# A change to a kernel

A Trainium2 kernel in raw Bass. Each change is traced through the code before it is run; then its result is given, and at the end why.

## The inputs

From the reference program:

~~~python
D_MODEL = 1024
BATCH = 1
SEQ = 256
DEPTH = 1
N_MEM = 256
EPS = 1e-5
NEG = -1e30
BIG = 1e30
N_HEADS_A = 8
N_KV_A = 2
HG_A = N_HEADS_A // N_KV_A
DH_A = 64
CMP_BLOCK = 32
CMP_STRIDE = 16
SUB_PER_CMP = CMP_BLOCK // CMP_STRIDE
SLC_BLOCK = 64
SUB_PER_SLC = SLC_BLOCK // CMP_STRIDE
N_SEL = 16
WINDOW = 512
PHI_HIDDEN = 128
Q_BLOCK = 64
N_HEADS_B = 4
DH_B = 128
CONV_K = 4
CHUNK = 64
NSA_Q = N_HEADS_A * DH_A
NSA_KV = N_KV_A * DH_A
NSA_GATES = 3 * N_HEADS_A
M_INNER = N_HEADS_B * DH_B
IN_COLS = NSA_Q + 6 * NSA_KV + NSA_GATES + 2 * M_INNER + 2 * N_HEADS_B + 2 * D_MODEL
N_HEADS_X = 4
DH_X = D_MODEL // N_HEADS_X
N_EXPERTS = 32
TOP_K = 4
D_FF = D_MODEL
SWIGLU_LIMIT = 7.0
SWIGLU_ALPHA = 1.702
MOE_BLOCK = 256
kernel_name = 'hybrid_nsa_mlstm_moe_block'
~~~

The reference program's inputs, by name, type and shape:

~~~text
x: float32 [1, 256, 1024]
mem: float32 [1, 256, 1024]
g_mix: float32 [1, 1024]
w_in: float32 [1, 1024, 4384]
pe_cmp_k: float32 [1, 32, 64]
pe_cmp_v: float32 [1, 32, 64]
w_phi1_k: float32 [1, 2048, 128]
w_phi2_k: float32 [1, 128, 64]
w_phi1_v: float32 [1, 2048, 128]
w_phi2_v: float32 [1, 128, 64]
w_conv: float32 [1, 4, 512]
b_conv: float32 [1, 512]
w_q_m: float32 [1, 4, 128, 128]
w_k_m: float32 [1, 4, 128, 128]
w_v_m: float32 [1, 4, 128, 128]
b_i: float32 [1, 4]
b_f: float32 [1, 4]
mh_gain: float32 [1, 512]
skip_m: float32 [1, 512]
w_up_a: float32 [1, 512, 1024]
w_up_b: float32 [1, 512, 1024]
w_o_mix: float32 [1, 1024, 1024]
g_x: float32 [1, 1024]
g_mem: float32 [1, 1024]
w_q_x: float32 [1, 1024, 1024]
w_k_x: float32 [1, 1024, 1024]
w_v_x: float32 [1, 1024, 1024]
w_o_x: float32 [1, 1024, 1024]
g_ffn: float32 [1, 1024]
w_router: float32 [1, 1024, 32]
b_router: float32 [1, 32]
w_gu: float32 [1, 32, 1024, 2048]
b_gu: float32 [1, 32, 2048]
w_down: float32 [1, 32, 1024, 1024]
b_down: float32 [1, 32, 1024]
g_final: float32 [1024]
~~~

## The kernel

This version passes the check below. Parts that the changes do not touch are left out, as marked.

~~~python
from contextlib import ExitStack
import concourse.bass as bass
from concourse import mybir
F32 = mybir.dt.float32
I32 = mybir.dt.int32
ALU = mybir.AluOpType
ACT = mybir.ActivationFunctionType
AX = mybir.AxisListType
P = 128
T = 256
TT = T // P
D = 1024
C = D // P
EPS = 1e-5
NEG = -1e30
HA, DA = 8, 64
PAIRS = HA // 2
CMP_BLOCK, CMP_STRIDE = 32, 16
NCMP = T // CMP_STRIDE - 1
CW = 16
HM, DM = 4, 128
HX = 4
NE, TOPK = 32, 4
SLOTS = 64
MORE = T // SLOTS - 1
NBLK = NE + T * TOPK // SLOTS - 1
BCOL = 48
# ... lines 28 to 34 left out
GW = XM0 - KW0
GCOL = GW + 2 * HM
R_MIX, R_X, R_MEM, R_FFN, R_BC, R_WC, R_GAIN, R_SKIP, R_PEK, R_PEV = 0, 8, 16, 24, 32, 36, 52, 56, 64, 96
SLOT_N = 6
SLOT_W = 4096
PIECES = ["q", "kcvs", "kwg", "xm", "phik", "phiv", "op", "ga0", "ga1", "gb0", "gb1",
          "kx0", "kx1", "vx0", "vx1", "ua", "ub", "om0", "om1", "qx0", "qx1", "ox0", "ox1"]
LAST_USE = {"q": "q1", "kcvs": "ksvs", "kwg": "if", "xm": "xm1", "phik": "cmpB", "phiv": "cmpB", "op": "op1",
# ... lines 43 to 45 left out
DMAS = {"kwg": 2, "phik": 2, "phiv": 2}
EXPERT_PIECES = ["gu0", "gu1", "gu2", "gu3", "dn0", "dn1"]
HEADS = 3
FILL = [("ga", n) for n in range(4)] + [("gb", n) for n in range(4)] + \
       [("kx", n) for n in range(4)] + [("vx", n) for n in range(4)]
def filler_names(step):
    return [f"{k}{n}" for k, n in FILL[2 * step:2 * step + 2]]
# ... lines 53 to 81 left out
BANKS = 8
ROUTING = [("rt", 4), ("slot", 5), ("pos", 7), ("cnt", 6), ("rank", 7), ("meta", 6), ("blk", 7)]
def placed_groups():
    at, uses = {}, [0] * BANKS
    for name, b in [(name, i % BANKS) for i, name in enumerate(group_order())] + ROUTING:
        at[name] = (b, uses[b])
        uses[b] += 1
    return at
AT = placed_groups()
YB = 0
GBK, UBK, XBK, ZBK = 4, 5, 6, 7
def program(nc, A, out):
    ctx = ExitStack()
    with ctx:
        def sb(name, shape, dt=F32):
            return ctx.enter_context(nc.sbuf_tensor(name, shape, dt))
        def sem(name):
            return ctx.enter_context(nc.semaphore(name))
        ps = ctx.enter_context(nc.psum_tensor("ps", [P, BANKS, 512], F32))
        ring = sb("ring", [P, SLOT_N, SLOT_W])
# ... lines 102 to 104 left out
        r_tp, r_hT = r_odd[1][:, 0:2 * HM * T], r_odd[1][:, 2 * HM * T:SLOT_W]
# ... lines 106 to 130 left out
        small_at = [0]
        def small(n):
            small_at[0] += n
            assert small_at[0] <= 512
            return sm[:, small_at[0] - n:small_at[0]]
        ss, msq, std, rstd = small(8), small(8), small(8), small(8)
# ... lines 137 to 147 left out
        cst = small(16)
        den = small(4)
        hsum = small(8)
        hst = small(8)
        brow = small(NE)
        cst2 = small(16)
        lnm = small(8)
        warm = small(1)
        nmaxx, rsumx, rinvx, rs16 = small(8), small(8), small(8), small(2)
        iota_p = small(2)
        gain2 = small(C)
        x_tok = r_x[:].rearrange("p (t d) -> p t d", t=TT)
        pT = r_x[:].rearrange("p (b k n) -> p b k n", b=2, k=2)
        mem_tok = r_mem.rearrange("p (t d) -> p t d", t=TT)
        vx = mem_tok
        xs = r_xs.rearrange("p (t d) -> p t d", t=TT)
        mqk = r_xs.rearrange("p (h k t) -> p h k t", h=HM, k=2)
        hT = r_hT.rearrange("p (c t) -> p c t", c=C)
        memT = r_memT[:].rearrange("p (c t) -> p c t", c=C)
        oxT = memT
# ... lines 168 to 224 left out
        gfin = r_xmc[:, 0:D]
# ... lines 226 to 233 left out
        y_slot = r_kx[:, 1024:1536]
# ... lines 235 to 237 left out
        loaded = [sem(f"loaded{i}") for i in range(SLOT_N)]
        freed = [sem(f"freed{i}") for i in range(SLOT_N)]
# ... lines 240 to 260 left out
        hn_ready, merged_ready = sem("hn_ready"), sem("merged_ready")
        cx_max, cx_inv, cx_prob = sem("cx_max"), sem("cx_inv"), sem("cx_prob")
        r_top, r_exp, r_gate = sem("r_top"), sem("r_exp"), sem("r_gate")
        r_ovf, r_sel = sem("r_ovf"), sem("r_sel")
        place_ready, placeg_ready = sem("place_ready"), sem("placeg_ready")
        gathered, xg_ready = sem("gathered"), sem("xg_ready")
        g_limited, sig_done, h_ready = sem("g_limited"), sem("sig_done"), sem("h_ready")
        cur_ready, ht_done, hT_ready, g_chain = sem("cur_ready"), sem("ht_done"), sem("hT_ready"), sem("g_chain")
        pt_done, scat_ready = sem("pt_done"), sem("scat_ready")
        yslot_ready, scattered = sem("yslot_ready"), sem("scattered")
        fin_sq, fin_v, fin_std = sem("fin_sq"), sem("fin_v"), sem("fin_std")
        out_ready, out_sem = sem("out_ready"), sem("out_sem")
        slot_of, need = {}, {}
        dmas = [0] * SLOT_N
        for n, name in enumerate(PIECES):
            s = n % SLOT_N
            dmas[s] += DMAS.get(name, 1)
            slot_of[name], need[name] = s, 16 * dmas[s]
        eslot = {name: (len(PIECES) + j) % SLOT_N for j, name in enumerate(EXPERT_PIECES)}
        def bank(name):
            return ps[:, AT[name][0], :]
        def drained_of(eng, name):
            b, turn = AT[name]
            eng.wait_ge(drained[b], turn + 1)
        def filled_of(eng, name):
            b, turn = AT[name]
            eng.wait_ge(filled[b], turn + 1)
        def is_block(i, n):
            return isinstance(i, int) and i == n
        def wslot(name, rows_, width):
            return ring[:, slot_of[name], 0:rows_ * width].rearrange("p (c n) -> p c n", c=rows_)
        w_in = A["w_in"][0].rearrange("(c p) n -> p c n", p=P)
        def cols(w, a, b):
            return w[0].rearrange("(c p) n -> p c n", p=P)[:, :, a:b]
        gu_dram = A["w_gu"].rearrange("l e (j p k) n -> (l e) j p k n", k=2, p=P)
        dn_dram = A["w_down"].rearrange("l e (j p k) n -> (l e) j p k n", k=4, p=P)
# ... lines 297 to 299 left out
        def _(sp):
            sp.dma_start(gmix, A["g_mix"][0].rearrange("(c p) -> c p", p=P)).then_inc(gmix_loaded, 16)
            x_dram = A["x"][0].rearrange("(t p) d -> p t d", p=P)
            for t in range(TT):
                sp.dma_start(x_tok[:, t], x_dram[:, t]).then_inc(x_loaded, 16)
            def piece(name):
                s = slot_of[name]
# ... lines 307 to 336 left out
                for dst, src in pairs:
                    sp.dma_start(dst, src).then_inc(loaded[s], 16)
            piece("q")
            m_dram = A["mem"][0].rearrange("(t p) d -> p t d", p=P)
# ... lines 341 to 363 left out
            def expert_piece(e, j):
                name = EXPERT_PIECES[j]
                s = eslot[name]
                if j < 4:
                    dst, src = ring[:, s].rearrange("p (k n) -> p k n", k=2), gu_dram[e, j]
                else:
                    dst, src = ring[:, s].rearrange("p (k n) -> p k n", k=4), dn_dram[e, j - 4]
                sp.dma_start(dst, src).then_inc(loaded[s], 16)
            def first_block(part):
                for j in part:
                    filled_of(sp, LAST_USE[PIECES[len(PIECES) + j - SLOT_N]])
                    expert_piece(0, j)
            def odd_half(e, j, k):
                sp.dma_start(odd_slot[j][:, k], gu_dram[e, j][:, k]).then_inc(odd_loaded[j], 16)
            def odd_heads(p):
                for j in range(HEADS):
                    sp.wait_ge(odd_freed[j], p)
                    sp.dma_start(odd_slot[j], gu_dram[p * 2 + 1, j]).then_inc(odd_loaded[j], 16)
            def even_heads(p):
                for j in range(HEADS):
                    sp.wait_ge(freed[eslot[EXPERT_PIECES[j]]], p)
                    expert_piece(p * 2, j)
            def others(i):
                for j in range(HEADS, 6):
                    sp.wait_ge(freed[eslot[EXPERT_PIECES[j]]], i)
                    expert_piece(i, j)
            first_block(range(2))
# ... lines 391 to 405 left out
            for p in (1, 2):
                odd_heads(p)
                others(p * 2)
                even_heads(p + 1)
                others(p * 2 + 1)
            with sp.Fori(3, NE // 2 - 1) as p:
                others(p * 2)
                odd_heads(p)
                others(p * 2 + 1)
                even_heads(p + 1)
            others(NE - 2)
            odd_heads(NE // 2 - 1)
            others(NE - 1)
            drained_of(sp, "meta")
            nblk = sp.value_load(cnt_i[0:1, 0:1], min_val=NE, max_val=NBLK)
            with sp.If(nblk > NE):
                with sp.Fori(NE, nblk) as i:
                    e = sp.value_load(cnt_i[0:1, bass.ds(i - (NE - 1), 1)], min_val=0, max_val=NE - 1)
                    for j in range(6):
                        sp.wait_ge(freed[eslot[EXPERT_PIECES[j]]], i - NE // 2 if j < HEADS else i)
                        expert_piece(e, j)
            for t in range(TT):
                sp.wait_ge(out_ready, t + 1)
                sp.dma_start(out[0, t * P:(t + 1) * P], x_tok[:, t]).then_inc(out_sem, 16)
            sp.wait_ge(out_sem, 16 * TT)
        @block.gpsimd
        def _(pool):
            count = [0]
            def link(ins):
                count[0] += 1
                ins.then_inc(p_chain, 1)
                pool.wait_ge(p_chain, count[0])
            pool.memset(vrow[:], 0.0).then_inc(vrow_clear, 1)
            pool.memset(hid_rows, 0.0)
            link(pool.memset(ident[:], 0.0))
            pool.memset(ones[:], 1.0)
            pool.memset(sm[:], 0.0)
            pool.memset(cnt_i[:], 0)
            pool.memset(mv[:], 1.0)
            pool.memset(pcmp[:], 0.0)
            pool.memset(causal[:], 0.0)
            link(pool.affine_select(out=ident[:], in_=ident[:], compare_op=ALU.not_equal, fill=1.0, base=0,
                                    pattern=[[-1, P]], channel_multiplier=1))
            pool.affine_select(out=causal[:, P:T], in_=causal[:, P:T], compare_op=ALU.is_ge, fill=NEG, base=0,
                               pattern=[[-1, P]], channel_multiplier=1)
            pool.affine_select(out=upper[:], in_=ones[:, 0:P], compare_op=ALU.is_ge, fill=0.0, base=0,
                               pattern=[[1, P]], channel_multiplier=-1)
            for t in range(TT):
                pool.affine_select(out=rmaskc[:, t], in_=rmaskc[:, t], compare_op=ALU.is_ge, fill=NEG,
                                   base=P * t - (CMP_BLOCK - 1), pattern=[[-CMP_STRIDE, CW]], channel_multiplier=1)
                last = pool.affine_select(out=mmaskc[:, t], in_=ones[:, 0:CW], compare_op=ALU.is_ge, fill=0.0,
                                          base=P * t - (CMP_BLOCK - 1), pattern=[[-CMP_STRIDE, CW]],
                                          channel_multiplier=1)
            last.then_inc(consts, 1)
            filled_of(pool, "pv3")
            pool.dma_start(x_tok, A["x"][0].rearrange("(t p) d -> p t d", p=P)).then_inc(x_again, 16)
            filled_of(pool, "om1_1")
            for q in range(4):
                pool.dma_start(bgu_rows[q * NE:(q + 1) * NE, :], A["b_gu"][0][:, q * 512:(q + 1) * 512])\
                    .then_inc(late_loaded, 16)
            pool.dma_start(bdn_rows, A["b_down"][0]).then_inc(late_loaded, 16)
            pool.dma_start(gain2.rearrange("p (j k) -> p j k", k=2), A["g_ffn"][0].rearrange("(j p k) -> p j k", p=P, k=2))\
                .then_inc(late_loaded, 16)
            filled_of(pool, "sx3")
            filled_of(pool, "pt1")
            pool.dma_start(wr, A["w_router"][0].rearrange("(c p) e -> p c e", p=P)).then_inc(wr_loaded, 16)
            pool.iota(idx16, pattern=[[1, 16]], base=0, channel_multiplier=0, allow_small_or_imprecise_dtypes=True)
            pool.iota(eidx, pattern=[[0, 2]], base=0, channel_multiplier=1, allow_small_or_imprecise_dtypes=True)
            pool.iota(iota_s, pattern=[[0, 2], [1, SLOTS]], base=0, channel_multiplier=0, allow_small_or_imprecise_dtypes=True)
            link(pool.memset(blksel4, 0.0))
            pool.memset(blkoff, 0.0)
            for q in range(4):
                link(pool.affine_select(out=blksel4[:, 0:NE], in_=blksel4[:, 0:NE], compare_op=ALU.not_equal, fill=1.0,
                                        base=-q * NE, pattern=[[-1, NE]], channel_multiplier=1))
            pool.affine_select(out=strict, in_=ones[:], compare_op=ALU.is_gt, fill=0.0, base=0,
                               pattern=[[1, T]], channel_multiplier=-1).then_inc(consts, 1)
            pool.wait_ge(odd_freed[2], NE // 2)
            pool.dma_start(gfin, A["g_final"].rearrange("(a d) -> a d", a=1).partition_broadcast(P))\
                .then_inc(gfin_loaded, 16)
        @block.scalar
        def _(act):
            count = [0]
            def link(ins):
                count[0] += 1
                ins.then_inc(a_chain, 1)
                act.wait_ge(a_chain, count[0])
            def squares(n, name, src, prefix=None):
                for t in range(TT):
                    if prefix:
                        drained_of(act, f"{prefix}0_{t}")
                        drained_of(act, f"{prefix}1_{t}")
                    nc.scalar.activation(junk[name][:, t * D:(t + 1) * D], src[:, t], ACT.Square,
                                         accum_out=ss[:, 2 * n + t:2 * n + t + 1]).then_inc(sq_done, 1)
                act.wait_ge(msq_ready, n + 1)
                nc.scalar.activation(std[:, 2 * n:2 * n + 2], msq[:, 2 * n:2 * n + 2], ACT.Sqrt).then_inc(std_ready, 1)
            def gained(name, dst, g0, n):
                filled_of(act, name)
                b, _ = AT[name]
                for j in range(2):
                    last = nc.scalar.activation(dst[:, 2 * n + j], bank(name)[:, j * T:(j + 1) * T], ACT.Copy,
                                                scale=vT[:, g0 + 2 * n + j:g0 + 2 * n + j + 1])
                last.then_inc(drained[b], 1)
            def copy(name, dst, src, func=ACT.Copy, **kw):
                filled_of(act, name)
                nc.scalar.activation(dst, src, func, **kw).then_inc(drained[AT[name][0]], 1)
            def square_root_table():
                nc.scalar.activation(warm, warm, ACT.Sqrt)
            act.wait_ge(consts, 1)
# ... lines 514 to 532 left out
            nc.scalar.activation(gates[:].rearrange("p t h b -> p (t h b)"),
                                 gates[:].rearrange("p t h b -> p (t h b)"), ACT.Tanh, scale=0.5).then_inc(gate_e, 1)
            copy("xm0", xm[:, 0:2], bank("xm0").rearrange("p (c t) -> p c t", c=2))
            act.wait_ge(fabs_ready, 1)
            link(nc.scalar.activation(rows[:, 3], rows[:, 2], ACT.Exp, scale=-1.0))
            nc.scalar.activation(rows[:, 3], rows[:, 3], ACT.Ln, bias=1.0).then_inc(softp_ready, 1)
            act.wait_ge(conv_ready, 1)
            nc.scalar.activation(r_xc, r_tmp, ACT.Tanh, scale=0.5).then_inc(silu_e, 1)
            drained_of(act, "vec")
            gained("te0", memT, R_MEM, 0)
            gained("te2", memT, R_MEM, 2)
            copy("op0", so[:, 0], bank("op0"), ACT.Tanh, scale=0.5)
            act.wait_ge(gelu_in, 1)
            nc.scalar.activation(hid2, hid2, ACT.Tanh, scale=0.7978845608028654).then_inc(gelu_e, 1)
            copy("op1", so[:, 1], bank("op1"), ACT.Tanh, scale=0.5)
            act.wait_ge(cm_in, 1)
            nc.scalar.activation(pcmp[:], pcmp[:], ACT.Exp).then_inc(cm_e, 1)
            drained_of(act, "mt")
            nc.scalar.activation(emcol, cmcol[:, 1], ACT.Exp, scale=-1.0).then_inc(em_done, 1)
            def filler(name):
                kind, n = name[:2], int(name[2])
                if kind == "ga":
                    copy(name, sga[:, 2 * n:2 * n + 2], bank(name).rearrange("p (c t) -> p c t", c=2),
                         ACT.Tanh, scale=0.5)
                elif kind == "gb":
                    copy(name, sgb[:, 2 * n:2 * n + 2], bank(name).rearrange("p (c t) -> p c t", c=2),
                         ACT.Tanh, scale=0.5)
                elif kind == "kx":
                    copy(name, kx[:, 2 * n:2 * n + 2], bank(name).rearrange("p (c t) -> p c t", c=2))
            for h in range(HA + 1):
# ... lines 563 to 580 left out
                if h == 1:
                    for m in range(HM):
                        filled_of(act, f"mq{m}")
                        nc.scalar.activation(mqk[:, m, 0], bank(f"mq{m}")[:, 0:T], ACT.Copy)
                        nc.scalar.activation(mqk[:, m, 1], bank(f"mq{m}")[:, T:2 * T], ACT.Copy,
                                             scale=float(DM) ** -0.5).then_inc(drained[AT[f"mq{m}"][0]], 1)
                if 2 <= h <= 5:
                    m = h - 2
                    drained_of(act, f"mb{m}")
                    nc.scalar.activation(r_dm[:, (m % 2) * 512:(m % 2) * 512 + 384],
                                         r_dm[:, (m % 2) * 512:(m % 2) * 512 + 384], ACT.Exp,
                                         scale=-1.0).then_inc(dm_e, 1)
                if h == 7:
                    act.wait_ge(var_ready, 1)
                    nc.scalar.activation(hst, lnm, ACT.Sqrt).then_inc(lstd_ready, 1)
                if h >= 2 and h % 2 == 0:
                    c = h // 2 - 1
# ... lines 598 to 605 left out
            def cross_exp(h):
                act.wait_ge(cx_max, h + 1)
                for t in range(TT):
                    j = 2 * (h % 2) + t
                    last = nc.scalar.activation(px[h // 2][:, j], bank(f"sx{h}")[:, t * T:(t + 1) * T], ACT.Exp,
                                                bias=nmaxx[:, 2 * h + t:2 * h + t + 1], scale=rs16[:, t:t + 1],
                                                accum_out=rsumx[:, 2 * h + t:2 * h + t + 1])
                last.then_inc(drained[AT[f"sx{h}"][0]], 1)
            def cross_scale(h):
                act.wait_ge(cx_inv, h + 1)
                for t in range(TT):
                    j = 2 * (h % 2) + t
                    last = nc.scalar.activation(px[h // 2][:, j], px[h // 2][:, j], ACT.Copy,
                                                scale=rinvx[:, 2 * h + t:2 * h + t + 1])
                last.then_inc(cx_prob, 1)
            def cross_out(h):
                copy(f"ox{h}", oxT[:, 2 * h:2 * h + 2], bank(f"ox{h}").rearrange("p (c t) -> p c t", c=2))
# ... lines 623 to 631 left out
            cross_scale(3)
            for h in range(HX):
                cross_out(h)
            square_root_table()
            squares(3, "ffn", x_tok, "ro")
            act.wait_ge(r_top, 1)
            for t in range(TT):
                last = nc.scalar.activation(gexp[:, t], lg[:, t], ACT.Exp, bias=negtop[:, t:t + 1])
            last.then_inc(r_exp, 1)
            def block_steps(i):
                act.wait_ge(g_limited, i + 1)
                nc.scalar.activation(sig, gact, ACT.Sigmoid, scale=1.702).then_inc(sig_done, 1)
                act.wait_ge(pt_done, i + 1)
                nc.scalar.activation(scat, ps[:, GBK, 0:T], ACT.Copy).then_inc(scat_ready, 1)
                act.wait_ge(freed[eslot["dn1"]], i + 1)
                nc.scalar.activation(y_slot, ps[:, ZBK, :], ACT.Copy).then_inc(yslot_ready, 1)
            block_steps(0)
            with act.Fori(1, NE) as i:
                block_steps(i)
            drained_of(act, "meta")
            nblk = act.value_load(cnt_i[0:1, 0:1], min_val=NE, max_val=NBLK)
            with act.If(nblk > NE):
                with act.Fori(NE, nblk) as i:
                    block_steps(i)
            square_root_table()
            act.wait_ge(scattered, nblk)
            for t in range(TT):
                nc.scalar.activation(r_hT[:, t * D:(t + 1) * D],
                                     ps[:, YB + 2 * t:YB + 2 * t + 2, :].rearrange("p b n -> p (b n)"), ACT.Square,
                                     accum_out=ss[:, t:t + 1]).then_inc(fin_sq, 1)
            act.wait_ge(fin_v, 1)
            nc.scalar.activation(std[:, 0:2], msq[:, 0:2], ACT.Sqrt).then_inc(fin_std, 1)
        @block.tensor
        def _(pe):
            mm = nc.tensor.matmul
            def begin(name):
                b, turn = AT[name]
                if turn:
                    pe.wait_ge(drained[b], turn)
                return ps[:, b, :]
            def end(name, ins):
                ins.then_inc(filled[AT[name][0]], 1)
            def weights(name):
                pe.wait_ge(loaded[slot_of[name]], need[name])
            def transpose4(name, src, n):
                o = begin(name)
                for j in range(2):
                    for t in range(TT):
                        last = nc.tensor.transpose(o[:, j * T + t * P:j * T + t * P + P],
                                                   src[:, t, (2 * n + j) * P:(2 * n + j + 1) * P], ident[:])
                end(name, last)
            def feature_group(name, ws, src, kk=C, ready=None):
                o = begin(name)
                for j, w in enumerate(ws):
                    for k in range(kk):
                        if ready and j == 0:
                            ready(k)
                        last = mm(o[:, j * T:(j + 1) * T], w(k), src[:, k, :], start=(k == 0), stop=(k == kk - 1))
                return last
            def token_part(o, w, n, src, t, ready=None):
                for k in range(C):
                    if ready:
                        ready(k)
                    last = mm(o, src[:, k, t * P:(t + 1) * P], w[:, k, 0:n], start=(k == 0), stop=(k == C - 1))
                return last
            def stationary(w, j):
                return lambda k: w[:, k, j * P:(j + 1) * P]
            def chunks_of(prefix):
                return lambda k: drained_of(pe, f"{prefix}{k // 2}")
# ... lines 701 to 920 left out
            def token_group(prefix, piece_name, src, n, t, ready):
                weights(f"{piece_name}{n}")
                name = f"{prefix}{n}_{t}"
                end(name, token_part(begin(name), wslot(f"{piece_name}{n}", C, 512), 512, src, t, ready))
# ... lines 925 to 938 left out
            def cross_query(n):
                weights(f"qx{n // 2}")
                w = wslot(f"qx{n // 2}", C, 512)
                j = 2 * (n % 2)
                end(f"qx{n}", feature_group(f"qx{n}", [stationary(w, j), stationary(w, j + 1)], hT,
                                            ready=chunks_of("tx")))
            def cross_scores(h):
                drained_of(pe, f"qx{h}")
                o = begin(f"sx{h}")
                for t in range(TT):
                    for k in range(2):
                        last = mm(o[:, t * T:(t + 1) * T], qx[:, 2 * h + k, t * P:(t + 1) * P], kx[:, 2 * h + k],
                                  start=(k == 0), stop=(k == 1))
                end(f"sx{h}", last)
            def cross_turn(h):
                pe.wait_ge(cx_prob, h + 1)
                o = begin(f"pt{h}")
                for mt in range(2):
                    for t in range(TT):
                        last = nc.tensor.transpose(o[:, mt * T + t * P:mt * T + t * P + P],
                                                   px[h // 2][:, 2 * (h % 2) + t, mt * P:(mt + 1) * P], ident[:])
                end(f"pt{h}", last)
            def cross_values(h):
                drained_of(pe, f"pt{h}")
                o = begin(f"ox{h}")
                for k in range(2):
                    for mt in range(2):
                        last = mm(o[:, k * T:(k + 1) * T], vx[:, mt, (2 * h + k) * P:(2 * h + k + 1) * P],
                                  pxT[:, h % 2, mt], start=(mt == 0), stop=(mt == 1))
                end(f"ox{h}", last)
# ... lines 969 to 1002 left out
            def gather_half(buf, q):
                for c in range(4):
                    for t in range(TT):
                        last = mm(ps[:, buf, c * P:(c + 1) * P], x_rows[:, t, 2 * q + c // 2, c % 2],
                                  place[:, t], start=(t == 0), stop=(t == 1))
                last.then_inc(gathered, 1)
            def gather_late():
                for c in range(C):
                    for t in range(TT):
                        last = mm(ps[:, XBK, c * SLOTS:(c + 1) * SLOTS], x_rows[:, t, c // 2, c % 2],
                                  place[:, t, 0:SLOTS], start=(t == 0), stop=(t == 1))
                last.then_inc(gathered, 1)
            def scatter():
                for t in range(TT):
                    for n in range(2):
                        half = slice(n * SLOTS, (n + 1) * SLOTS)
                        last = mm(ps[:, YB + 2 * t + n, :], scat[half, t * P:(t + 1) * P], y_slot[half, :],
                                  start=False, stop=False, skip_group_check=True)
                last.then_inc(scattered, 1)
            def halves(bk, stationary_, moving, start, stop):
                for n in range(2):
                    last = mm(ps[n * SLOTS:(n + 1) * SLOTS, bk, :], stationary_, moving(n), start=start, stop=stop,
                              skip_group_check=True)
                return last
            def slots_by_expert():
                o = begin("pos")
                mm(o[0:NE, 0:T], mask[:, 0], strict, start=True, stop=False)
                mm(o[0:NE, P:T], mask[:, 1], strict[:, 0:P], start=False, stop=True)
                for t in range(TT):
                    last = mm(o[0:NE, T + t * P:T + t * P + P], mask[:, t], ident[:], start=True, stop=True)
                end("pos", last)
            def gates_and_counts():
                o = begin("cnt")
                for t in range(TT):
                    mm(o[0:NE, t * P:(t + 1) * P], gate[:, t], ident[:], start=True, stop=True)
                for t in range(TT):
                    last = mm(o[0:NE, T:T + 1], mask[:, t], ones[:, 0:1], start=(t == 0), stop=(t == 1))
                end("cnt", last)
            def further_ranks():
                pe.wait_ge(r_ovf, 1)
                o = begin("rank")
                mm(o[0:NE, 0:MORE], strict[0:NE, 0:NE], ovf, start=True, stop=False)
                end("rank", mm(o[0:NE, 0:MORE], ones[0:NE, 0:NE], ovs, start=False, stop=True))
            def further_tables():
                pe.wait_ge(r_sel, 1)
                o = begin("meta")
                mm(o[0:1, 0:16], eidx[0:NE, 0:1], blksel[:, more], start=True, stop=True)
                end("meta", mm(o[0:1, 16:16 + MORE], ones[0:NE, 0:1], ovf, start=True, stop=True))
                o = begin("blk")
                for t in range(TT):
                    mm(o[:, t * 16:(t + 1) * 16], posT[:, t * P:(t + 1) * P], blksel[:, more], start=True, stop=False)
                    mm(o[:, t * 16:(t + 1) * 16], ones[0:NE, 0:P], blkoff[:, more], start=False, stop=True)
                    last = mm(o[:, (2 + t) * 16:(3 + t) * 16], gateT[:, t * P:(t + 1) * P], blksel[:, more],
                              start=True, stop=True)
                end("blk", last)
            def down_biases():
                drained_of(pe, "cnt")
                for t in range(TT):
                    for n in range(2):
                        mm(ps[:, YB + 2 * t + n, :], gateT[:, t * P:(t + 1) * P], bdn_rows[:, n * 512:(n + 1) * 512],
                           start=False, stop=False, skip_group_check=True)
            def piece_rows(j, uses, odd):
                if odd and j < HEADS:
                    pe.wait_ge(odd_loaded[j], uses * 16 + 32)
                    return lambda k, a: odd_slot[j][:, k, a:a + 512]
                s = eslot[EXPERT_PIECES[j]]
                pe.wait_ge(loaded[s], uses * 16 + (16 * dmas[s] + 16))
                w = ring[:, s].rearrange("p (k n) -> p k n", k=2 if j < 4 else 4)
                return lambda k, a: w[:, k, a:a + 512]
            def biases():
                for b in range(2):
                    for n in range(2):
                        q = 2 * b + n
                        mm(ps[n * SLOTS:(n + 1) * SLOTS, GBK + b, :], cur[q * NE:(q + 1) * NE, :],
                           bgu_rows[q * NE:(q + 1) * NE, :], start=True, stop=False, skip_group_check=True)
            def gate_up(xs_, i, heads_used, odd, after):
                for j in range(4):
                    w = piece_rows(j, heads_used if j < HEADS else i, odd)
                    for k in range(2):
                        kk = 2 * j + k
                        for b in range(2):
                            last = halves(GBK + b, xs_(kk), lambda n: w(k, b * D + n * 512), False, kk == 7)
                    last.then_inc(odd_freed[j] if odd and j < HEADS else freed[eslot[EXPERT_PIECES[j]]], 1)
                    after(j)
            def turn_places():
                for t in range(TT):
                    last = nc.tensor.transpose(ps[:, GBK, t * P:(t + 1) * P], placeg[:, t], ident[:])
                last.then_inc(pt_done, 1)
            def turn_hidden():
                for c in range(4):
                    last = nc.tensor.transpose(ps[:, ZBK, c * P:(c + 1) * P], hact_rows[:, c], ident[:])
                last.then_inc(ht_done, 1)
            def down(i, odd):
                for j in range(2):
                    w = piece_rows(4 + j, i, odd)
                    for k in range(4):
                        last = halves(ZBK, hactT[:, k, j], lambda n: w(k, n * 512), j == 0 and k == 0,
                                      j == 1 and k == 3)
                    last.then_inc(freed[eslot[EXPERT_PIECES[4 + j]]], 1)
            def tables(j):
                if j == 0:
                    slots_by_expert()
                    gates_and_counts()
                elif j == 1:
                    further_ranks()
                elif j == 2:
                    further_tables()
                else:
                    down_biases()
                    drained_of(pe, "blk")
                    drained_of(pe, "meta")
            def expert_block(i, pair, buf, odd, with_tables=False):
                pe.wait_ge(xg_ready, pair * 2 + 2)
                if with_tables:
                    pe.wait_ge(yslot_ready, i)
                gate_up(lambda kk: xg[:, buf, kk, odd * SLOTS:(odd + 1) * SLOTS], i, pair, odd,
                        tables if with_tables else lambda j: None)
                if not is_block(i, 0):
                    pe.wait_ge(yslot_ready, i)
                    pe.wait_ge(scat_ready, i)
                    scatter()
# ... lines 1124 to 1138 left out
            def late_block(i):
# ... lines 1140 to 1151 left out
                down(i, False)
                pe.wait_ge(yslot_ready, i + 1)
                pe.wait_ge(scat_ready, i + 1)
                scatter()
            def four_blocks(n, tables_in=None):
                for e in range(4):
                    expert_block(n * 4 + e, n * 2 + e // 2, e // 2, e % 2, e == tables_in)
# ... lines 1159 to 1166 left out
            pe.wait_ge(late_loaded, 16 * 6)
            pe.wait_ge(cur_ready, 1)
            biases()
            four_blocks(0)
            with pe.Fori(1, 6) as n:
                four_blocks(n)
            four_blocks(6, 0)
            four_blocks(7)
            pe.wait_ge(yslot_ready, NE)
            pe.wait_ge(scat_ready, NE)
            scatter()
            nblk = pe.value_load(cnt_i[0:1, 0:1], min_val=NE, max_val=NBLK)
            with pe.If(nblk > NE):
                with pe.Fori(NE, nblk) as i:
                    late_block(i)
        @block.vector
        def _(dve):
            count = [0]
            V = nc.vector
            def link(ins):
                count[0] += 1
                ins.then_inc(v_chain, 1)
                dve.wait_ge(v_chain, count[0])
            def drain(name, ins):
                ins.then_inc(drained[AT[name][0]], 1)
            def norm(n, src, dst):
                dve.wait_ge(sq_done, 2 * n + 2)
                V.tensor_scalar(msq[:, 2 * n:2 * n + 2], ss[:, 2 * n:2 * n + 2], 1.0 / D, EPS, ALU.mult, ALU.add)\
                    .then_inc(msq_ready, 1)
                dve.wait_ge(std_ready, n + 1)
                link(V.reciprocal(rstd[:, 2 * n:2 * n + 2], std[:, 2 * n:2 * n + 2]))
                for t in range(TT if dst is not None else 0):
                    V.tensor_scalar(dst[:, t], src[:, t], rstd[:, 2 * n + t:2 * n + t + 1], None, ALU.mult)\
                        .then_inc(xs_ready, 1)
            def gained(name, dst, g0, n):
                filled_of(dve, name)
                g = vT[:, g0 + 2 * n:g0 + 2 * n + 2].unsqueeze(2).broadcast_to([P, 2, T])
                drain(name, V.tensor_tensor(dst[:, 2 * n:2 * n + 2],
                                            bank(name).rearrange("p (c t) -> p c t", c=2), g, ALU.mult))
            def col(r):
                return vT[:, r:r + 1]
# ... lines 1208 to 1324 left out
            def filler(name):
                kind, n = name[:2], int(name[2])
                if kind == "vx":
                    filled_of(dve, name)
                    drain(name, V.tensor_copy(vx[:, n % 2, (n // 2) * 512:(n // 2) * 512 + 512], bank(name)))
            for h in range(HA + 1):
# ... lines 1331 to 1390 left out
                if h == 6:
# ... lines 1392 to 1398 left out
                    link(V.tensor_reduce(lnm, sq, AX.X, ALU.add))
                    V.tensor_scalar(lnm, lnm, 1.0 / DM, EPS, ALU.mult, ALU.add).then_inc(var_ready, 1)
                    for m in range(HM):
                        V.tensor_scalar(ybT[:, m], xc[:, m], col(R_SKIP + m), None, ALU.mult)
# ... lines 1403 to 1419 left out
            for n in range(4):
# ... lines 1421 to 1427 left out
                V.tensor_tensor(sga[:, 2 * n:2 * n + 2], sga[:, 2 * n:2 * n + 2], sgb[:, 2 * n:2 * n + 2], ALU.add)\
                    .then_inc(merged_ready, 1)
            def residual(prefix, n, t, scale):
                name = f"{prefix}{n}_{t}"
                filled_of(dve, name)
                xv = x_tok[:, t, n * 512:(n + 1) * 512]
                drain(name, V.scalar_tensor_tensor(out=xv, in0=bank(name), scalar=scale, in1=xv, op0=ALU.mult,
                                                   op1=ALU.add))
            def residual_and_turned(prefix, scale, turned, g0):
                for n, t in ((0, 0), (0, 1), (1, 0)):
                    residual(prefix, n, t, scale)
                gained(f"{turned}0", hT, g0, 0)
                gained(f"{turned}1", hT, g0, 1)
                residual(prefix, 1, 1, scale)
                gained(f"{turned}2", hT, g0, 2)
                gained(f"{turned}3", hT, g0, 3)
# ... lines 1444 to 1447 left out
            def cross_max(h):
                name = f"sx{h}"
                j = slice(2 * h, 2 * h + 2)
                filled_of(dve, name)
                link(V.tensor_reduce(nmaxx[:, j], bank(name).rearrange("p (t m) -> p t m", t=TT), AX.X, ALU.max,
                                     negate=True))
                V.tensor_tensor(nmaxx[:, j], nmaxx[:, j], rs16, ALU.mult).then_inc(cx_max, 1)
            def cross_inv(h):
                drained_of(dve, f"sx{h}")
                V.reciprocal(rinvx[:, 2 * h:2 * h + 2], rsumx[:, 2 * h:2 * h + 2]).then_inc(cx_inv, 1)
            def cross_turned(h):
                filled_of(dve, f"pt{h}")
                drain(f"pt{h}", V.tensor_copy(pxT[:, h % 2], bank(f"pt{h}").rearrange("p (m t) -> p m t", m=2)))
# ... lines 1461 to 1514 left out
            def pick_expert(i):
                V.tensor_copy(cur, blksel4[:, bass.ds(i, 1)].broadcast_to([P, SLOTS])).then_inc(cur_ready, 1)
            def find_slots(i, experts):
                for e in range(experts):
                    for t in range(TT):
                        last = V.tensor_scalar(place[:, t, e * SLOTS:(e + 1) * SLOTS], iota_s[:, 0:SLOTS],
                                               pos_b[:, t, bass.ds(i + e, 1)], rstd[:, 6 + t:7 + t],
                                               ALU.is_equal, ALU.mult)
                last.then_inc(place_ready, 1)
            def take_half(n, bank_, buf, q):
                dve.wait_ge(gathered, n + 1)
                V.tensor_tensor(xg[:, buf, 4 * q:4 * q + 4], ps[:, bank_, :].rearrange("p (c s) -> p c s", c=4),
                                gain_half[q], ALU.mult).then_inc(xg_ready, 1)
            def take_late(i):
                dve.wait_ge(gathered, i + 1)
                V.tensor_tensor(xg[:, 0, :, 0:SLOTS], ps[:, XBK, :].rearrange("p (c s) -> p c s", c=C), gain_ffn,
                                ALU.mult).then_inc(xg_ready, 1)
# ... lines 1532 to 1570 left out
            def places_with_gates(i):
                for t in range(TT):
                    last = V.tensor_scalar(placeg[:, t], iota_s, pos_b[:, t, bass.ds(i, 1)],
                                           gate_b[:, t, bass.ds(i, 1)], ALU.is_equal, ALU.mult)
                last.then_inc(placeg_ready, 1)
            def hidden(i):
                dve.wait_ge(freed[eslot["gu3"]], i + 1)
                V.tensor_scalar(gact, ps[:, GBK, :], 7.0, None, ALU.min).then_inc(g_limited, 1)
                V.tensor_scalar(uact, ps[:, UBK, :], -7.0, 7.0, ALU.max, ALU.min).then_inc(g_chain, 1)
                dve.wait_ge(g_limited, i + 1)
                dve.wait_ge(g_chain, i * 2 + 1)
                V.scalar_tensor_tensor(out=uact, in0=uact, scalar=1.0, in1=gact, op0=ALU.add, op1=ALU.mult)\
                    .then_inc(g_chain, 1)
                dve.wait_ge(g_chain, i * 2 + 2)
                dve.wait_ge(sig_done, i + 1)
                V.tensor_tensor(hact, uact, sig, ALU.mult).then_inc(h_ready, 1)
            def hidden_turned(i):
                dve.wait_ge(ht_done, i + 1)
                V.tensor_copy(hactT.rearrange("p c n s -> p (c n s)"), ps[:, ZBK, :]).then_inc(hT_ready, 1)
            def block_steps(i, buf, odd, with_tables=False):
                if not is_block(i, 0):
                    dve.wait_ge(scat_ready, i)
                places_with_gates(i)
                if not odd and not is_block(i, NE - 2):
                    find_slots(i + 2, 2)
                if with_tables:
                    further_blocks()
                hidden(i)
                if not is_block(i, NE - 1):
                    pick_expert(i + 1)
                if not (is_block(i, NE - 2) or is_block(i, NE - 1)):
                    take_half(i + 2, XBK, 1 - buf, odd)
                hidden_turned(i)
            def late_steps(i):
                find_slots(i, 1)
                pick_expert(i)
                take_late(i)
                places_with_gates(i)
                hidden(i)
                hidden_turned(i)
                dve.wait_ge(scat_ready, i + 1)
            def four_blocks(n, tables_in=None):
                for e in range(4):
                    block_steps(n * 4 + e, e // 2, e % 2, e == tables_in)
            find_slots(0, 2)
            pick_expert(0)
            dve.wait_ge(late_loaded, 16 * 6)
            take_half(0, XBK, 0, 0)
            take_half(1, ZBK, 0, 1)
            four_blocks(0)
            with dve.Fori(1, 6) as n:
                four_blocks(n)
            four_blocks(6, 0)
            four_blocks(7)
            dve.wait_ge(scat_ready, NE)
            nblk = dve.value_load(cnt_i[0:1, 0:1], min_val=NE, max_val=NBLK)
            with dve.If(nblk > NE):
                with dve.Fori(NE, nblk) as i:
                    late_steps(i)
            dve.wait_ge(fin_sq, 2)
            dve.wait_ge(gfin_loaded, 16)
            V.tensor_scalar(msq[:, 0:2], ss[:, 0:2], 1.0 / D, EPS, ALU.mult, ALU.add).then_inc(fin_v, 1)
            dve.wait_ge(fin_std, 1)
            V.reciprocal(rstd[:, 0:2], std[:, 0:2]).then_inc(fin_v, 1)
            dve.wait_ge(fin_v, 2)
            for t in range(TT):
                V.scalar_tensor_tensor(out=x_tok[:, t], in0=ps[:, YB + 2 * t:YB + 2 * t + 2, :]
                                       .rearrange("p b n -> p (b n)"), scalar=rstd[:, t:t + 1], in1=gfin,
                                       op0=ALU.mult, op1=ALU.mult).then_inc(out_ready, 1)
_INS = ["x", "mem", "g_mix", "w_in", "pe_cmp_k", "pe_cmp_v", "w_phi1_k", "w_phi2_k", "w_phi1_v", "w_phi2_v",
        "w_conv", "b_conv", "w_q_m", "w_k_m", "w_v_m", "b_i", "b_f", "mh_gain", "skip_m", "w_up_a", "w_up_b",
        "w_o_mix", "g_x", "g_mem", "w_q_x", "w_k_x", "w_v_x", "w_o_x", "g_ffn", "w_router", "b_router",
        "w_gu", "b_gu", "w_down", "b_down", "g_final"]
def kernel(**inputs):
    import numpy as _np
    import concourse.bacc as _bacc
    from concourse import mybir as _mybir
    from concourse.bass_utils import run_bass_kernel_spmd as _run
    nc = _bacc.Bacc("TRN2", target_bir_lowering=False, num_devices=1)
    arrays, args = {}, {}
    for name in _INS:
        a = _np.ascontiguousarray(inputs[name])
        arrays[f"in_{name}_dram"] = a
        args[name] = nc.dram_tensor(f"in_{name}_dram", a.shape, _mybir.dt.from_np(a.dtype), kind="ExternalInput").ap()
    out = nc.dram_tensor("out_0_dram", (1, T, D), F32, kind="ExternalOutput").ap()
# ... lines 1656 to 1659 left out
~~~

## The check

Each version is built for the chip and then run in the instruction-level simulator with its race detector on. The run must end, and the outputs must be finite and agree with the reference within bounds. A version can fail by a data race, a semaphore race, a deadlock, NaN or inf, wrong values, a read of memory that it has not written, or a refusal by the build. The simulator fills memory that was never written with NaN and refuses most reads of bytes that still belong to an earlier tile.

## Change 1, to the kernel above

~~~diff
--- before.py
+++ after.py
@@ -155,6 +155,7 @@
         warm = small(1)
         nmaxx, rsumx, rinvx, rs16 = small(8), small(8), small(8), small(2)
         iota_p = small(2)
+        eps_col = small(1)
         gain2 = small(C)
         x_tok = r_x[:].rearrange("p (t d) -> p t d", t=TT)
         pT = r_x[:].rearrange("p (b k n) -> p b k n", b=2, k=2)
@@ -267,8 +268,10 @@
         g_limited, sig_done, h_ready = sem("g_limited"), sem("sig_done"), sem("h_ready")
         cur_ready, ht_done, hT_ready, g_chain = sem("cur_ready"), sem("ht_done"), sem("hT_ready"), sem("g_chain")
         pt_done, scat_ready = sem("pt_done"), sem("scat_ready")
-        yslot_ready, scattered = sem("yslot_ready"), sem("scattered")
-        fin_sq, fin_v, fin_std = sem("fin_sq"), sem("fin_v"), sem("fin_std")
+        yslot_ready, scattered = sem("yslot_ready"), [sem(f"scattered{t}") for t in range(TT)]
+        rest_loaded = [sem(f"rest_loaded{j}") for j in range(6 - HEADS)]
+        last_rest = sem("last_rest")
+        eps_ready, fin_std, fin_rstd = sem("eps_ready"), sem("fin_std"), sem("fin_rstd")
         out_ready, out_sem = sem("out_ready"), sem("out_sem")
         slot_of, need = {}, {}
         dmas = [0] * SLOT_N
@@ -413,9 +416,18 @@
                 odd_heads(p)
                 others(p * 2 + 1)
                 even_heads(p + 1)
+            def last_others():
+                for j in range(HEADS, 6):
+                    s = eslot[EXPERT_PIECES[j]]
+                    sp.wait_ge(freed[s], NE - 1)
+                    n = 2 if j < 4 else 4
+                    dst = ring[:, s].rearrange("p (k n) -> p k n", k=n)
+                    src = gu_dram[NE - 1, j] if j < 4 else dn_dram[NE - 1, j - 4]
+                    sp.dma_start(dst[:, 0:n // 2], src[:, 0:n // 2]).then_inc(loaded[s], 16)
+                    sp.dma_start(dst[:, n // 2:n], src[:, n // 2:n]).then_inc(rest_loaded[j - HEADS], 16)
             others(NE - 2)
             odd_heads(NE // 2 - 1)
-            others(NE - 1)
+            last_others()
             drained_of(sp, "meta")
             nblk = sp.value_load(cnt_i[0:1, 0:1], min_val=NE, max_val=NBLK)
             with sp.If(nblk > NE):
@@ -425,9 +437,11 @@
                         sp.wait_ge(freed[eslot[EXPERT_PIECES[j]]], i - NE // 2 if j < HEADS else i)
                         expert_piece(e, j)
             for t in range(TT):
-                sp.wait_ge(out_ready, t + 1)
-                sp.dma_start(out[0, t * P:(t + 1) * P], x_tok[:, t]).then_inc(out_sem, 16)
-            sp.wait_ge(out_sem, 16 * TT)
+                for n in range(2):
+                    part = slice(n * 512, (n + 1) * 512)
+                    sp.wait_ge(out_ready, 2 * t + n + 1)
+                    sp.dma_start(out[0, t * P:(t + 1) * P, part], x_tok[:, t, part]).then_inc(out_sem, 16)
+            sp.wait_ge(out_sem, 16 * 2 * TT)
         @block.gpsimd
         def _(pool):
             count = [0]
@@ -638,29 +652,34 @@
             for t in range(TT):
                 last = nc.scalar.activation(gexp[:, t], lg[:, t], ACT.Exp, bias=negtop[:, t:t + 1])
             last.then_inc(r_exp, 1)
-            def block_steps(i):
+            def block_steps(i, last=False):
                 act.wait_ge(g_limited, i + 1)
                 nc.scalar.activation(sig, gact, ACT.Sigmoid, scale=1.702).then_inc(sig_done, 1)
                 act.wait_ge(pt_done, i + 1)
                 nc.scalar.activation(scat, ps[:, GBK, 0:T], ACT.Copy).then_inc(scat_ready, 1)
+                if last:
+                    square_root_table()
                 act.wait_ge(freed[eslot["dn1"]], i + 1)
-                nc.scalar.activation(y_slot, ps[:, ZBK, :], ACT.Copy).then_inc(yslot_ready, 1)
+                n = T if last else 512
+                nc.scalar.activation(y_slot[:, 0:n], ps[:, ZBK, 0:n], ACT.Copy).then_inc(yslot_ready, 1)
             block_steps(0)
-            with act.Fori(1, NE) as i:
+            with act.Fori(1, NE - 1) as i:
                 block_steps(i)
+            block_steps(NE - 1, True)
             drained_of(act, "meta")
             nblk = act.value_load(cnt_i[0:1, 0:1], min_val=NE, max_val=NBLK)
             with act.If(nblk > NE):
                 with act.Fori(NE, nblk) as i:
                     block_steps(i)
-            square_root_table()
-            act.wait_ge(scattered, nblk)
-            for t in range(TT):
-                nc.scalar.activation(r_hT[:, t * D:(t + 1) * D],
-                                     ps[:, YB + 2 * t:YB + 2 * t + 2, :].rearrange("p b n -> p (b n)"), ACT.Square,
-                                     accum_out=ss[:, t:t + 1]).then_inc(fin_sq, 1)
-            act.wait_ge(fin_v, 1)
-            nc.scalar.activation(std[:, 0:2], msq[:, 0:2], ACT.Sqrt).then_inc(fin_std, 1)
+                square_root_table()
+            act.wait_ge(eps_ready, 1)
+            for t in range(TT):
+                act.wait_ge(scattered[t], nblk)
+                link(nc.scalar.activation(r_hT[:, t * D:(t + 1) * D],
+                                          ps[:, YB + 2 * t:YB + 2 * t + 2, :].rearrange("p b n -> p (b n)"), ACT.Square,
+                                          accum_out=ss[:, t:t + 1]))
+                nc.scalar.activation(std[:, t:t + 1], ss[:, t:t + 1], ACT.Sqrt, scale=1.0 / D,
+                                     bias=eps_col).then_inc(fin_std, 1)
         @block.tensor
         def _(pe):
             mm = nc.tensor.matmul
@@ -1018,7 +1037,7 @@
                         half = slice(n * SLOTS, (n + 1) * SLOTS)
                         last = mm(ps[:, YB + 2 * t + n, :], scat[half, t * P:(t + 1) * P], y_slot[half, :],
                                   start=False, stop=False, skip_group_check=True)
-                last.then_inc(scattered, 1)
+                    last.then_inc(scattered[t], 1)
             def halves(bk, stationary_, moving, start, stop):
                 for n in range(2):
                     last = mm(ps[n * SLOTS:(n + 1) * SLOTS, bk, :], stationary_, moving(n), start=start, stop=stop,
@@ -1061,6 +1080,9 @@
                     for n in range(2):
                         mm(ps[:, YB + 2 * t + n, :], gateT[:, t * P:(t + 1) * P], bdn_rows[:, n * 512:(n + 1) * 512],
                            start=False, stop=False, skip_group_check=True)
+            def second_half(j, i):
+                if is_block(i, NE - 1) and j >= HEADS:
+                    pe.wait_ge(rest_loaded[j - HEADS], 16)
             def piece_rows(j, uses, odd):
                 if odd and j < HEADS:
                     pe.wait_ge(odd_loaded[j], uses * 16 + 32)
@@ -1079,6 +1101,8 @@
                 for j in range(4):
                     w = piece_rows(j, heads_used if j < HEADS else i, odd)
                     for k in range(2):
+                        if k == 1:
+                            second_half(j, i)
                         kk = 2 * j + k
                         for b in range(2):
                             last = halves(GBK + b, xs_(kk), lambda n: w(k, b * D + n * 512), False, kk == 7)
@@ -1096,6 +1120,8 @@
                 for j in range(2):
                     w = piece_rows(4 + j, i, odd)
                     for k in range(4):
+                        if k == 2:
+                            second_half(4 + j, i)
                         last = halves(ZBK, hactT[:, k, j], lambda n: w(k, n * 512), j == 0 and k == 0,
                                       j == 1 and k == 3)
                     last.then_inc(freed[eslot[EXPERT_PIECES[4 + j]]], 1)
@@ -1173,6 +1199,7 @@
             four_blocks(6, 0)
             four_blocks(7)
             pe.wait_ge(yslot_ready, NE)
+            pe.wait_ge(last_rest, 1)
             pe.wait_ge(scat_ready, NE)
             scatter()
             nblk = pe.value_load(cnt_i[0:1, 0:1], min_val=NE, max_val=NBLK)
@@ -1622,21 +1649,23 @@
                 four_blocks(n)
             four_blocks(6, 0)
             four_blocks(7)
+            V.memset(eps_col, EPS).then_inc(eps_ready, 1)
+            dve.wait_ge(freed[eslot["dn1"]], NE)
+            V.tensor_copy(y_slot[:, T:512], ps[:, ZBK, T:512]).then_inc(last_rest, 1)
             dve.wait_ge(scat_ready, NE)
             nblk = dve.value_load(cnt_i[0:1, 0:1], min_val=NE, max_val=NBLK)
             with dve.If(nblk > NE):
                 with dve.Fori(NE, nblk) as i:
                     late_steps(i)
-            dve.wait_ge(fin_sq, 2)
             dve.wait_ge(gfin_loaded, 16)
-            V.tensor_scalar(msq[:, 0:2], ss[:, 0:2], 1.0 / D, EPS, ALU.mult, ALU.add).then_inc(fin_v, 1)
-            dve.wait_ge(fin_std, 1)
-            V.reciprocal(rstd[:, 0:2], std[:, 0:2]).then_inc(fin_v, 1)
-            dve.wait_ge(fin_v, 2)
-            for t in range(TT):
-                V.scalar_tensor_tensor(out=x_tok[:, t], in0=ps[:, YB + 2 * t:YB + 2 * t + 2, :]
-                                       .rearrange("p b n -> p (b n)"), scalar=rstd[:, t:t + 1], in1=gfin,
-                                       op0=ALU.mult, op1=ALU.mult).then_inc(out_ready, 1)
+            for t in range(TT):
+                dve.wait_ge(fin_std, t + 1)
+                V.reciprocal(rstd[:, t:t + 1], std[:, t:t + 1]).then_inc(fin_rstd, 1)
+                dve.wait_ge(fin_rstd, t + 1)
+                for n in range(2):
+                    part = slice(n * 512, (n + 1) * 512)
+                    V.scalar_tensor_tensor(out=x_tok[:, t, part], in0=ps[:, YB + 2 * t + n, :], scalar=rstd[:, t:t + 1],
+                                           in1=gfin[:, part], op0=ALU.mult, op1=ALU.mult).then_inc(out_ready, 1)
 _INS = ["x", "mem", "g_mix", "w_in", "pe_cmp_k", "pe_cmp_v", "w_phi1_k", "w_phi2_k", "w_phi1_v", "w_phi2_v",
         "w_conv", "b_conv", "w_q_m", "w_k_m", "w_v_m", "b_i", "b_f", "mh_gain", "skip_m", "w_up_a", "w_up_b",
         "w_o_mix", "g_x", "g_mem", "w_q_x", "w_k_x", "w_v_x", "w_o_x", "g_ffn", "w_router", "b_router",
~~~

### Trace

1. The hunks, in order.
   - `eps_col = small(1)`: one more column of `sm`; `gain2` shifts by one.
   - Semaphores: `scattered` becomes a list of two; `rest_loaded` (three), `last_rest`, `eps_ready` and `fin_rstd` are new; `fin_sq` and `fin_v` go.
   - SP: `last_others()` splits block 31's pieces 3, 4 and 5 into halves. The output goes in four DMAs.
   - ACT: block 31 leaves the loop, calls `square_root_table()` early and copies only `ps[:, ZBK, 0:256]`. The tail runs per `t` with Sqrt of `ss/D + eps`.
   - PE: `scattered[t]` per half; `second_half` waits; a `last_rest` wait before the final scatter.
   - DVE: memset of `eps_col`, a copy of `ps[:, ZBK, T:512]` into `y_slot[:, T:512]`, and a tail per `t` and half.

2. Space. `small` asserts a total of 512 floats. Lines 137 to 147 are left out, so the total cannot be formed; growth is 4 bytes per partition. Semaphores grow by five net; their full list is also partly left out. Nothing printed shows an overflow.

3. Does `last_others` keep the slot counts? For j = 3, n = 2: rows 0:1 raise `loaded[s]` by 16 and rows 1:2 raise `rest_loaded[0]` by 16. For j = 4 and 5, n = 4: rows 0:2 and 2:4, with `rest_loaded[1]` and `[2]`. `loaded[s]` still gains 16 for block 31, so `uses * 16 + (16 * dmas[s] + 16)` holds for later blocks. The guard `sp.wait_ge(freed[s], NE - 1)` equals the one in `others(31)`.

4. Does PE wait before each second half? `four_blocks(7)` gives i = 28 to 31 as Python integers, so `is_block(31, 31)` is true. In `gate_up`, j = 3, k = 1 waits `rest_loaded[0]`; j below 3 skips. In `down`, k = 2 waits `rest_loaded[1]`, then `[2]`. Rows k = 0, 1 of `down` lie in the first half. The late DMA into these slots waits `freed >= 32`, raised by PE after those waits. This closes for register-valued i too: `late_block` reads slots filled whole.

5. Could a list-valued `scattered` break a wait? The printed waiter is `act.wait_ge(scattered[t], nblk)`. Scatter runs once for each of `nblk` blocks, and each call raises both semaphores once. The Trainium skill's TensorE page says matmuls complete in program order, so the last matmul of t covers both its banks. Lines of `expert_block` and `late_block` are left out and are not guessed at.

6. Can ACT's early tail collide with PE? With t = 0 ACT reads banks 0 and 1 while PE may write banks 2 and 3 for t = 1. ACT waits `scattered[1]` before banks 2 and 3. DVE reads banks 0 and 1 after `fin_std >= 1`, which follows ACT's linked Square of them, while ACT reads banks 2 and 3. No bank is shared there. The Square's scratch `r_hT` is now written while PE may still read `scat` and `y_slot`; `y_slot` is in `r_kx`, and the definition of `scat` is left out.

7. Statistics. `link` on Square orders `ss[:, t]` before Sqrt reads it. `eps_col` is written by DVE with `eps_ready`, which ACT awaits. `std[:, t]` goes to DVE by `fin_std` at 1 and 2; `rstd[:, t]` is re-read after `fin_rstd >= t + 1`. The formula sqrt(ss/1024 + 1e-5) equals the old one. `V.reciprocal` no longer waits on the removed `fin_v`, but `fin_std` covers ACT. Columns 6 and 7 of `rstd` are untouched.

8. Output. DVE raises `out_ready` four times in order t, n; SP waits 1, 2, 3, 4 and then `out_sem >= 64`. `gfin` still has its `gfin_loaded` wait. This closes.

9. ACT block 31: `Fori(1, 31)` covers blocks 1 to 30, then `block_steps(31, True)`; `yslot_ready` still reaches 32. The Sqrt warm-up touches only `warm`. If late blocks run, Sigmoid displaces the table and the second `square_root_table()` inside the `If` follows.

10. Who writes `y_slot` before the final scatter reads it? ACT writes columns 0:256 (`yslot_ready >= 32`) and DVE writes 256:512 (`last_rest >= 1`); PE waits both. Scatter of block 30 is printed after `gate_up` in `expert_block(31)`. Both writers wait `freed[eslot["dn1"]] >= 32`, raised in `down(31)`. That `down` comes after scatter(30) is the order `late_block` and the `yslot_ready` wait suggest; the lines joining them in `expert_block` are left out. The SBUF columns are disjoint.

11. Are the two readers of ZBK ordered against each other? ACT runs `act.wait_ge(freed[eslot["dn1"]], i + 1)` with i = 31, then reads `ps[:, ZBK, 0:n]` with n = 256. DVE runs `dve.wait_ge(freed[eslot["dn1"]], NE)`, then reads `ps[:, ZBK, T:512]`. Both wait for 32 on one semaphore, raised by one matmul. ZBK is bank 7, a single 2 KiB bank of 512 floats; columns 0:256 and 256:512 are both in it, on all 128 partitions and so in every quadrant.

12. Does anything else separate them? DVE's preceding work is `hidden_turned(31)`, which must finish before `down(31)`, and a one-column memset. ACT's preceding work is the scatter-table copy and the Sqrt warm-up, which can finish during `down`. Neither waits on `last_rest` or `yslot_ready` of the other; only PE does. So on the natural schedule both start on the same increment.

13. Does disjointness excuse it? The Trainium skill's PSUM page states that ScalarE and VectorE accessing the same bank and quadrant at once raise `PSUM_COLLISION`, reads against reads included and disjoint columns included, and that colliding reads return wrong data. The earlier sharing of a bank by ACT and DVE, in `cross_max` and `cross_exp`, is ordered by `cx_max`. Here no such line exists.

14. Deadlock: DVE's new wait needs `down(31)`, which needs `hT_ready`, issued by DVE beforehand, and SP's halves, which need only `freed >= 31`. No cycle follows.

15. Weighing: semaphore counts, weights halves, statistics and output close. The unclosed point is the unordered ACT and DVE read of bank 7, reached in every run. The expected failure is a PSUM bank conflict; the doubt left is whether the check treats two reads of one bank as a conflict.

Verdict before the run: it fails with a data race (chance of passing: 42 in 100).

### Result

The version failed with a data race.

~~~text
PsumBankConflict: PSUM bank conflict (core 0): Activation READ(ps) and the earlier DVE READ(ps) both use PSUM bank 7, partitions 0-31, and nothing orders them: the earlier instruction is DVE instruction #676 and engine Activation is only synchronized with DVE instructions through #674.
Prior Instruction I-5065 : DVE TensorCopy wait:S[freed4]>=32 out=[dt.float32@r_kx_set+1280:[[2048, 128], [1, 256]]] in=[dt.float32@ps_set+3840:[[4096, 128], [1, 256]]]  update:S[last_rest]++1
Current Instruction I-776 : ACT Activation wait:S[freed4]>=32 out=[dt.float32@r_kx_set+1024:[[2048, 128], [1, 256]]] in=[dt.float32@ps_set+3584:[[4096, 128], [1, 256]], 0, 1, 0] func=ActivationFunctionType.Copy  update:S[yslot_ready]++1
~~~

## Trying a fix

Step 11 found this fault: the DVE copy I-5065 (`last_rest`) and the ACT copy I-776 (`yslot_ready`) both wait for `freed4 >= 32` and read bank 7, `ZBK`. A repair can order them or part their banks; `XBK` keeps the two copies concurrent.

~~~diff
--- before.py
+++ after.py
@@ -1123,6 +1123,13 @@
                         if k == 2:
                             second_half(4 + j, i)
-                        last = halves(ZBK, hactT[:, k, j], lambda n: w(k, n * 512), j == 0 and k == 0,
-                                      j == 1 and k == 3)
+                        if is_block(i, NE - 1):
+                            for n in range(2):
+                                for b, bk in enumerate((ZBK, XBK)):
+                                    last = mm(ps[n * SLOTS:(n + 1) * SLOTS, bk, 0:T], hactT[:, k, j],
+                                              w(k, n * 512)[:, b * T:(b + 1) * T], start=j == 0 and k == 0,
+                                              stop=j == 1 and k == 3, skip_group_check=True)
+                        else:
+                            last = halves(ZBK, hactT[:, k, j], lambda n: w(k, n * 512), j == 0 and k == 0,
+                                          j == 1 and k == 3)
                     last.then_inc(freed[eslot[EXPERT_PIECES[4 + j]]], 1)
             def tables(j):
@@ -1652,5 +1659,5 @@
             V.memset(eps_col, EPS).then_inc(eps_ready, 1)
             dve.wait_ge(freed[eslot["dn1"]], NE)
-            V.tensor_copy(y_slot[:, T:512], ps[:, ZBK, T:512]).then_inc(last_rest, 1)
+            V.tensor_copy(y_slot[:, T:512], ps[:, XBK, 0:T]).then_inc(last_rest, 1)
             dve.wait_ge(scat_ready, NE)
             nblk = dve.value_load(cnt_i[0:1, 0:1], min_val=NE, max_val=NBLK)
~~~

In block 31 ACT reads bank 7 and DVE reads bank 6, so the conflict goes. DVE's last take from `XBK` is covered by the `xg_ready >= 32` wait, and late gathers follow `last_rest`. Each bank starts its own accumulation, and the last matmul still raises `freed`. The risk is the left-out part of `expert_block`: it likely calls `down` with the integer 31 and gathers nothing there. The early `r_hT` scratch write is a smaller doubt. Chance of passing: 82 in 100.

The patched version passed the check.

The run confirms that separate banks end the conflict and that reusing `XBK` in block 31 races with nothing in the check; the patched version was not run on a chip. The patch cures the fault and keeps both copies unordered. It gives up no overlap, but block 31's `down` issues 32 matmuls instead of 16. The forecast guessed at left-out lines of `expert_block`, and marked this as likely. No other printed place needs mending.

## Why change 1 failed

The rule is the check's bank rule, which the Trainium skill's PSUM page states too: two engines need an order on a shared bank and quadrant, even for reads. Before the change, ACT was the sole evacuator of that result.

A chip would likely be harmed: one increment releases both engines, and the page measures `PSUM_COLLISION` and wrong data where such reads overlap. This pair was not run on a chip.

The trace in hindsight. The verdict was right. Steps 11 to 13 decided it, and they hold.

Step 7 is false in "`V.reciprocal` no longer waits on the removed `fin_v`": before the change it waited on `fin_std` and raised `fin_v`, so it had no such wait to lose. Step 2's "Semaphores grow by five net" stands: seven are added, counting one for `scattered`, and two are removed.

Step 10 rested on left-out lines of `expert_block`, step 6 on the unseen definition of `scat`, and steps 2 and 5 on other left-out lines. The patched version passed the check with those parts of the change unaltered, so none of them hid a second fault that the check finds. The message settles step 15's doubt: the check counts two reads of one bank as a conflict.

To carry over. When a change splits the evacuation of one PSUM bank between ScalarE and VectorE, check that waits order the two reads wherever they share a 32-partition quadrant; disjoint columns of the same bank and quadrants do not separate them, while different banks or quadrants do.
